# A change to a kernel

A Trainium2 kernel in raw Bass. Each change is traced through the code before it is run; then its result is given, and at the end why.

## The inputs

From the reference program:

~~~python
D_MODEL = 1024
BATCH = 1
SEQ = 256
DEPTH = 2
CHUNK = 64
HEAD_DIM = 64
ROT_DIM = HEAD_DIM // 4
ROPE_THETA = 500000.0
N_HEADS_A = 6
N_HEADS_B = 5
N_HEADS_C = 5
WIDTH_A = N_HEADS_A * HEAD_DIM
WIDTH_B = N_HEADS_B * HEAD_DIM
WIDTH_C = N_HEADS_C * HEAD_DIM
MIX_WIDTH = WIDTH_A + WIDTH_B + WIDTH_C
IDX_HEADS = 8
IDX_DIM = 64
TOPK_MAX = 256
PREV_CHUNKS = 8
BAND = (PREV_CHUNKS + 1) * CHUNK
REL_CLIP = 128
Q_BLOCK = 128
N_BRANCH = 3
FFN_HIDDEN = -(-8 * D_MODEL // (3 * 256)) * 256
RMS_EPS = 1e-6
FORGET_BIAS_LO = 2.0
FORGET_BIAS_HI = 6.0
SPLIT_SIZES = (WIDTH_A, WIDTH_A, WIDTH_A, IDX_HEADS * IDX_DIM, IDX_DIM, IDX_HEADS,
               3 * WIDTH_B, 3 * WIDTH_C, N_HEADS_C, N_BRANCH * D_MODEL)
IN_WIDTH = sum(SPLIT_SIZES)
N_MIXERS = 2
MOBA_HEADS = 16
MOBA_BLOCK = 256
MOBA_TOPK = 3
MOBA_Q_CHUNK = 32
DIL_GROUPS = ((128, 1), (512, 4), (2048, 16))
DIL_HEADS_PER_GROUP = 4
DIL_HEADS = DIL_HEADS_PER_GROUP * len(DIL_GROUPS)
DIL_BLOCK = 128
def setup_inputs(seed=0):
    out = dict(first_inputs(seed))
    for name, value in second_inputs(seed + 1).items():
        if name != "x":
            out[name + "_2"] = value
    return out
def setup_inputs(seed=0):
    import zlib
    import numpy as np
    out = dict(_drawn_inputs(seed))
    spreads = {}
    factors = {'ada_b': 3.32, 'norm1_g': 3.155}
    for name, (base, spread) in spreads.items():
        noise = np.random.default_rng([zlib.crc32(name.encode()), seed]).standard_normal(out[name].shape)
        drawn = base * np.exp(spread * noise) if base else spread * noise
        out[name] = __import__('jax').numpy.asarray(drawn.astype(out[name].dtype))
    for name, factor in factors.items():
        out[name] = (out[name] * factor).astype(out[name].dtype)
    return out
~~~

## The kernel

This version passes the check below. Parts that the changes do not touch are left out, as marked.

~~~python
from contextlib import ExitStack
import numpy as np
import concourse.bass as bass
from concourse import mybir
F32 = mybir.dt.float32
F32R = mybir.dt.float32r
I32 = mybir.dt.int32
ALU = mybir.AluOpType
ACT = mybir.ActivationFunctionType
AX_X = mybir.AxisListType.X
P = 128
S = 256
# ... lines 13 to 27 left out
RMS_EPS, LN_EPS = 1e-6, 1e-5
# ... lines 29 to 49 left out
def proj_pieces(j):
    out = []
    for a, b, d in zip(PROJ_SRC, PROJ_SRC[1:], PROJ_DST):
# ... lines 53 to 58 left out
        else:
            out.append([lo - j * PW, d, hi - lo])
# ... lines 61 to 73 left out
POOLED_AT = (1, 5, 10, 14, 19, 23, 28, 32)
BRANCHES = ((0, "C"), (1, "C"), (0, "B"), (0, "A"), (1, "B"), (1, "A"))
BRANCH_K = {"A": (0, (0, 1, 2)), "B": (3, (0, 1, 2)), "C": (5, (3, 4, 5))}
def constants():
# ... lines 78 to 80 left out
    parts = [("ident", np.eye(P)), ("eps", np.tile(np.array([[RMS_EPS, LN_EPS]]), (P, 1)))]
    rot = DH // 4
    inv = np.float32(500000.0) ** (-np.arange(0, rot, 2, dtype=np.float32) / np.float32(rot))
    parts.append(("inv", np.tile(inv.astype(np.float32)[None], (P, 1))))
    parts += [("causal", np.where(d >= 0, 0.0, NEG))]
    parts += [("band", np.where(k // CHUNK <= (P + p) // CHUNK, 0.0, NEG))]
    parts.append(("tri", np.where(P + p <= np.arange(3 * P)[None, :], 1 / SCALE, 0.0)))
    inv2 = (1.0 / (np.float32(10000.0) ** (np.arange(0, DH, 2, dtype=np.float32) / np.float32(DH)))).astype(np.float32)
    for t in range(NT):
        ang = ((t * P + p).astype(np.float32) * inv2[None]).astype(np.float32).astype(np.float64)
        parts.append((f"cc{t}", np.concatenate([np.cos(ang), np.cos(ang)], 1)))
        parts.append((f"ss{t}", np.concatenate([-np.sin(ang), np.sin(ang)], 1)))
    for g, (window, dil) in enumerate(DIL):
        parts.append((f"dil{g}", np.where((d >= 0) & (d <= window) & (d % dil == 0), 0.0, NEG)))
    at, cols = {}, 0
    for name, a in parts:
        at[name] = (cols, cols + a.shape[1])
        cols += a.shape[1]
    return np.concatenate([a for _, a in parts], 1).astype(np.float32), at
class Signal:
    def __init__(self, sem, name, book):
        self.sem, self.name, self.known, self.new = sem, name, book[0], book[1]
# ... lines 103 to 107 left out
    def at(self, event):
        return self.known[self.name, event] if self.known else 1
def plan():
    chunks, stream = [], []
    count = {"w": 0, "ada": 0, "vec": 0}
    pair = [0]
    def dilated_out(key, cc):
        c = dict(key=key, kind="gemm", pair=pair[0] % 2, ncols=CW, units=[])
        pair[0] += 1
        for k0, step, order in DIL_TILES:
# ... lines 118 to 120 left out
            c["units"].append(u)
        chunks.append(c)
        return c
    def chunk(key, src, row0, ktiles, col0, ncols, steps=None):
        c = dict(key=key, kind="gemm", pair=pair[0] % 2, ncols=ncols, units=[])
        pair[0] += 1
        for k0 in range(0, ktiles, UNIT_K):
# ... lines 128 to 131 left out
            c["units"].append(u)
        chunks.append(c)
        return c
    def tile_chunk(key, tiles):
        c = dict(key=key, kind="gemm", pair=pair[0] % 2, ncols=CW, units=[])
        pair[0] += 1
        for name, l, n in tiles:
            c["units"].append(dict(kind="w", index=count["w"], n=UNIT_K, ncols=CW, src=("tiles", name, l, n)))
            count["w"] += 1
        chunks.append(c)
# ... lines 142 to 146 left out
    def ada(l, c):
        units = []
        for i in range(KT // UNIT_K):
            units.append(dict(kind="ada", index=count["ada"], l=l, c=c, i=i))
            count["ada"] += 1
        return dict(key=("ada", l, c), kind="ada", units=units, bank=FIRST_BANK.get((l, c), c % 2))
    def norm1_g(l, half):
        return vec(("norm1_g", l, half), ("norm1_g", l), half * CW)
    def ada_vecs(l, c):
        vs = [vec(("ada_b", l, c), ("ada_b", l), c * CW)]
        if c in (2, 3):
            vs.append(norm1_g(l, c - 2))
        if c in (8, 9):
            vs.append(vec(("norm2_g", l, c - 8), ("norm2_g", l), (c - 8) * CW))
        return vs
    def put(c, vec_args=None):
        stream.extend(c["units"][:-1])
        if vec_args:
            stream.append(vec(*vec_args))
        stream.append(c["units"][-1])
    def phase(parts, adas, summed=True, lead=0, tail=0, carried=()):
        units = [(l, c, n) for l, c in adas for n in range(KT // UNIT_K)]
        made = {}
        total = sum(2 if args[0][0] == "fft" else -(-args[3] // UNIT_K) for _, args in parts) - lead - tail
        seen = sent = 0
        for vec_args, args in parts:
            done = []
            c = tile_chunk(*args) if args[0][0] == "fft" else chunk(*args)
            for n, u in enumerate(c["units"]):
                if vec_args and n == len(c["units"]) - 1:
                    stream.append(vec(*vec_args))
                stream.append(u)
                seen += 1
                while sent * total < (seen - lead) * len(units) and sent < len(units):
                    l, a, i = units[sent]
                    if i == 0:
                        made[l, a] = ada(l, a)
                    last_ = i == KT // UNIT_K - 1
                    if last_ and summed:
                        stream.extend(ada_vecs(l, a))
                    stream.append(made[l, a]["units"][i])
                    if last_:
                        done.append(made[l, a])
                    sent += 1
            if vec_args == parts[0][0] and args == parts[0][1]:
                chunks.extend(carried)
            if summed:
                chunks.extend(done)
        return list(made.values())
    scale0, shift0, scale1, shift1 = first = [ada(0, c) for c in (2, 0, 3, 1)]
    chunks.extend(first)
    stream.extend(scale0["units"] + shift0["units"])
    for l in range(DEPTH):
        parts = []
        for j in range(N_PROJ):
            n = min(PW, PROJ_W - j * PW)
            parts.append(((("b_in", l, j), ("b_in", l), j * PW, n), (("proj", l, j), ("w_in", l), 0, KT, j * PW, n)))
        if l == 0:
            (vec0, args0), (vec1, args1) = parts[:2]
            c0, c1 = chunk(*args0), chunk(*args1)
            stream.extend(c0["units"][0:2] + scale1["units"][0:2] + c1["units"][0:1] + scale1["units"][2:4] + shift1["units"][0:1])
            stream.extend(c1["units"][1:2] + shift1["units"][1:4])
            for c, v in ((c0, vec0), (c1, vec1)):
# ... lines 210 to 216 stand in the diff
        for cc, b in BRANCHES:
            k0, at = BRANCH_K[b]
            parts.append((None, (("branch", l, cc, b), ("w_branch", l), k0 * P, 3, cc * CW, CW,
                                 [[[(at[0], 0)], [(at[1], 1)]], [[(at[2], 0)]]])))
        late = phase(parts, [(l, 8), (l, 9)] if l == 0 else [], summed=False, tail=4)
        for cc in range(D // CW):
            put(chunk(("wout", l, cc), ("w_out", l), 0, KT, cc * CW, CW))
            if cc == 0:
                for a in late:
                    stream.extend(ada_vecs(*a["key"][1:]))
                chunks.extend(late)
        parts = []
        parts.append((None, (("ffg", l, 0), ("w_ffn_in", l), 0, KT, 0, CW)))
        parts.append((None, (("ffu", l, 0), ("w_ffn_in", l), 0, KT, FFN, CW)))
        for n in range(CW // P, FFN // P):
            parts.append((None, (("fft", l, n), [("w_ffn_tiles", l, n), ("w_ffn_tiles", l, FFN // P + n)])))
        if l + 1 < DEPTH:
            parts.append((None, (("ffo", l, 0), ("w_ffn_out", l), 0, FFN // P, 0, CW)))
            phase(parts, [(l, 10), (l, 11)] + [(l + 1, c) for c in range(5)], lead=SPLIT, tail=9)
        else:
            phase(parts, [(l, 10), (l, 11)], lead=SPLIT, tail=8)
        if l + 1 < DEPTH:
            rest = chunk(("ffo", l, 1), ("w_ffn_out", l), 0, FFN // P, CW, CW)
            gate1 = ada(l + 1, 5)
            for n, u in enumerate(rest["units"]):
                stream.append(u)
                if n % 2 and n // 2 < len(gate1["units"]):
                    if n // 2 == len(gate1["units"]) - 1:
                        stream.extend(ada_vecs(l + 1, 5))
                    stream.append(gate1["units"][n // 2])
            continue
        for cc in range(D // CW):
            put(chunk(("ffo", l, cc), ("w_ffn_out", l), 0, FFN // P, cc * CW, CW))
    stream.extend(vec(("final_g", h), ("final_g",), h * CW) for h in range(2))
    for i in range(2):
        heads = (MOBA_H, DIL_H)[i]
        w = 3 * heads * DH
        for j in range(-(-w // CW)):
            n = min(CW, w - j * CW)
            put(chunk(("qkv", i, j), (("moba_w_qkv", "dil_w_qkv")[i],), 0, KT, j * CW, n))
        for cc in range(2):
            put(dilated_out(("wo", i, cc), cc) if i else chunk(("wo", i, cc), ("moba_w_o",), 0, heads * DH // P, cc * CW, CW))
# ... lines 259 to 267 left out
    for kind in ("ada", "w"):
# ... lines 269 to 271 left out
    for c in chunks:
        place = c["pair"] if c["kind"] == "gemm" else ("ada", c["bank"])
# ... lines 274 to 289 left out
def program(nc, ctx, dram, out, cat, book):
# ... lines 291 to 298 left out
    ada_ring = [i for i in ring if i["kind"] == "ada"]
# ... lines 300 to 312 left out
    def place(name, shape, dt=F32, at=None):
# ... lines 314 to 317 left out
        top.append(offset + size)
# ... lines 319 to 348 left out
        t, at = place(name, shape, at=free_at[0])
# ... lines 350 to 458 left out
    product = signal("product")
    drained = signal("drained")
# ... lines 461 to 493 left out
        return (l, c) not in FIRST_BANK and ADA_HOME[l][c] != "mod"
    def ada_done_by(u):
        if (u["l"], u["c"], u["i"]) in PE_UNITS:
            return ada_multiplied
        return ada_pooled if u["home"] == "mod" else ada_used
    def vec_ready(e, name):
        v = vec_of[name]
        e.wait_ge(vec_in[v["index"] % NV], 16 * (v["index"] // NV + 1))
        return VEC[:, v["index"] % NV, 0:v["ncols"]]
    vectors = [i for i in stream if i["kind"] == "vec"]
    last_unit = {c["key"]: c["units"][-1]["index"] for c in chunks if c["kind"] == "gemm"}
    def freed_by(vec):
        what, *ix = vec["name"]
        if what in ("norm1_g", "norm2_g"):
            return drained, ("ada", ix[0], ix[1] + (2 if what == "norm1_g" else 8))
        if what in ("ada_b", "b_in", "b_gate"):
            return drained, ({"ada_b": "ada", "b_in": "proj", "b_gate": "gate"}[what], *ix)
        return vec_used, vec["name"]
    pooled = [i for i in ada_ring if i["home"] == "mod"]
    low_order = [(u["l"], u["c"]) for u in ada_ring if u["i"] == 0 and in_two(u["l"], u["c"])]
    low_slot = {chunk_: n % 2 for n, chunk_ in enumerate(low_order)}
    block = ctx.enter_context(nc.Block())
    @block.sync
    def _(sp):
        sp.dma_start(COND, dram["c"].rearrange("b (p k) -> (b p) k", p=P)).then_inc(c_in, 16)
        sp.dma_start(CON[:, 0:n_early], dram["constants"][:, 0:n_early]).then_inc(const_in, 16)
        for item in stream:
            if item["kind"] == "vec":
                n = item["index"]
                if n >= NV:
                    signal_, event = freed_by(vectors[n - NV])
                    sp.wait_ge(signal_.sem, signal_.at(event))
                (name, *ix), col0, ncols = item["src"]
                a = dram[name]
                row = (a[ix[0]:ix[0] + 1, :] if ix else a.rearrange("(a n) -> a n", a=1))[:, col0:col0 + ncols]
                sp.dma_start(VEC[:, n % NV, 0:ncols], row.to_broadcast([P, ncols])).then_inc(vec_in[n % NV], 16)
                continue
            old = item["evicts"]
            if item["kind"] == "ada" and item["home"] == "mod" and item["turn"]:
                continue
            if old is not None and old["kind"] == "w":
                sp.wait_ge(lo_ready.sem, lo_ready.at((old["index"], old["n"] - 1)))
            elif old is not None:
# ... lines 537 to 543 stand in the diff
                if (l, c, i) == (0, 4, 0):
                    sp.dma_start(CON[:, n_early:n_const], dram["constants"][:, n_early:n_const]).then_inc(late_const_in, 16)
                if (l, c, i) == (0, 0, 1):
                    for t in range(NT):
                        sp.dma_start(X[:, t, :], dram["x"][0, t * P:(t + 1) * P, :]).then_inc(x_in[t], 16)
                src = dram["ada_w"][l].rearrange("(p k) n -> p k n", p=P)[:, i * UNIT_K:(i + 1) * UNIT_K, c * CW:(c + 1) * CW]
                sp.dma_start(ada_raw(item), src).then_inc(ada_in[item["home"]][item["slot"]], 16)
            else:
                if item["src"][0] == "tiles":
                    _, name, l, tile = item["src"]
                    n, ncols = UNIT_K, CW
                    a = dram[name][l, tile].rearrange("p (k n) -> p k n", k=UNIT_K)
                else:
                    src, row0, n, col0, ncols = item["src"]
                    step = item["step"] if "step" in item else 1
                    a = tile_rows(src)[row0:row0 + ((n - 1) * step + 1) * P, col0:col0 + ncols].rearrange("(k p) n -> p k n", p=P)[:, ::step, :]
                key = item["index"]
                if key == dil_at:
                    sp.wait_ge(masked.sem, masked.at((DEPTH - 1, HI + HB + HC - 1)))
                    a0, b0 = cat["dil0"][0], cat["dil2"][1]
                    sp.dma_start(DILM[:, :, :], dram["constants"][:, a0:b0].rearrange("p (g k) -> p g k", g=3)).then_inc(dil_in, 16)
                sp.dma_start(RAW[:, item["slot"], 0:n, 0:ncols], a).then_inc(raw_in[item["slot"]], 16)
        for t in range(NT):
            if t == 0:
                sp.wait_ge(rows.sem, rows.at(("h", ("end2", 1), 0, 1)))
                sp.dma_start(out[0, 0:P, :], X[:, 0, :]).then_inc(out_in, 16)
                continue
            for half in range(2):
                sp.wait_ge(vec_used.sem, vec_used.at(("ln_mlp_b", 1, half)))
                if half:
                    sp.wait_ge(pool_made.sem, pool_made.at("last rows"))
                sp.dma_start(out[0, P:S, half * CW:(half + 1) * CW], X[:, 1, half * CW:(half + 1) * CW]).then_inc(out_in, 16)
        sp.wait_ge(out_in, 16 * (NT + 1))
    @block.gpsimd
    def _(pool):
        first_gate = by_key["gate", 0, 0]["units"][0]["index"]
        sums_left = list(pooled)
        def modulation_sum(u):
            pool.wait_ge(act_side.sem, act_side.at(("scaled", u["index"])))
            total = MOD[:, u["c"] * CW:(u["c"] + 1) * CW]
            for k in range(UNIT_K):
                kt = u["i"] * UNIT_K + k
                if kt == 0:
# ... lines 587 to 602 left out
        for u in (i for i in ring if i["kind"] == "w"):
# ... lines 604 to 616 left out
            if u["index"] - first_gate in POOLED_AT:
                modulation_sum(sums_left.pop(0))
# ... lines 619 to 625 left out
    def _(pe):
        todo = [c for c in chunks]
        def values_drained(i):
            if i == 0:
                pe.wait_ge(act_side.sem, act_side.at("values"))
            else:
                pe.wait_ge(drained.sem, drained.at(("qkv", i, first_values(i) + 1)))
        def pair_free(c):
# ... lines 634 to 648 left out
            else:
                pe.wait_ge(drained.sem, drained.at(c["before"]))
        def unit(c, i, A, tiles=range(NT), only=None, amid=None):
            u = c["units"][i]
            if i == 0 and tiles[0] == 0 and not only and c["before"] is not None:
# ... lines 654 to 673 left out
            elif i == len(c["units"]) - 1:
                ins.then_inc(product.sem, product.mark(("first tile", c["key"])))
        def tile_free(c, i):
# ... lines 677 to 679 left out
            elif what == "fft" and l == 0:
# ... lines 681 to 684 left out
            elif what == "fft" and i == 0:
                pe.wait_ge(rows.sem, rows.at(("gate tile", l, n)))
            elif what == "fft":
                pe.wait_ge(drained.sem, drained.at(c["before"]))
            elif i == 0:
# ... lines 690 to 707 left out
        def turned_product(key, between=None):
            c = todo.pop(0)
# ... lines 710 to 714 left out
        def ending(A, following=None):
            c = todo.pop(0)
# ... lines 717 to 736 left out
        def beginning(tag, src, ready, A):
            c = todo.pop(0)
# ... lines 739 to 760 left out
        def gemms(A, n=None, until=None):
            while todo and (todo[0]["key"][0] in until or todo[0]["kind"] == "ada"):
                c = todo.pop(0)
                if c["kind"] == "ada":
# ... lines 765 to 779 left out
        def sums():
            while todo and todo[0]["kind"] == "ada":
                ada_sum(todo.pop(0))
        def turn_and_start(tag, src, ready, A, ntiles=KT, turned_before=0, between=None):
            n_groups = -(-ntiles // 2)
            c = todo.pop(0)
            for n in range(n_groups + 1):
                if between and n == 2:
                    ada_sum(between)
                if turned_before <= n < n_groups:
                    turn(tag, src, range(n_groups), n, ready, ntiles)
                if n:
                    pe.wait_ge(turned_lo.sem, turned_lo.at((tag, n - 1)))
                    unit(c, n - 1, A)
        def wide(tag, following):
            c = todo.pop(0)
            for i in range(len(c["units"])):
                pe.wait_ge(turned_lo.sem, turned_lo.at((tag, 0, 1) if i < CW // P // 2 else (tag, "tile", 2 * i + 1)))
                unit(c, i, AT)
            sums()
            ending(AT, following)
        def attention(tag, heads, src, weave, pipe):
            real = lambda h: 0 <= h < len(heads) and heads[h]["kind"] != "I"
            def weigh_pair(h):
                if real(h) and h % 2:
                    bank = BANK[pipe["tp"][h - 1]]
                    pe.wait_ge(p_turned.sem, p_turned.at((tag, h)))
                    values = [heads[h - 1 + n]["v"] for n in range(2)]
                    turned_probs = [pipe["pt"][:, (h - 1 + n) % pipe["n_pt"], :] for n in range(2)]
                    for n in range(2):
                        pe.matmul(bank[n * DH:(n + 1) * DH, 0:S], src[:, 0, values[n]:values[n] + DH], turned_probs[n][:, 0:S], start=True, stop=False)
                    for n in range(2):
                        ins = pe.matmul(bank[n * DH:(n + 1) * DH, P:S], src[:, 1, values[n]:values[n] + DH], turned_probs[n][:, S:S + P], start=False, stop=True)
                    ins.then_inc(headed.sem, headed.mark((tag, h)))
            def turn_head(h):
                if real(h):
                    pe.wait_ge(evened.sem, evened.at((tag, h)))
                    if h % 2 and pipe["tp"][h - 1] == pipe["tp"][h]:
                        pe.wait_ge(p_turned.sem, p_turned.at((tag, h - 1)))
                    elif real(h - 2) and pipe["tp"][h - 2] == pipe["tp"][h]:
                        pe.wait_ge(turned_lo.sem, turned_lo.at((("o", tag), (h - HI) // 2 - 1)))
                    bank = BANK[pipe["tp"][h]]
                    for at, cols in ((0, slice(S, S + P)), (P, slice(0, P)), (2 * P, slice(P, S))):
                        ins = pe.transpose(bank[:, at:at + P], SM[:, h % N_SM, cols], con("ident"))
                    ins.then_inc(p_in_psum.sem, p_in_psum.mark((tag, h)))
            for k in range(len(heads) + pipe["weigh"]):
                h = k - pipe["score"]
                if 0 <= h < len(heads) and h % 2 == 0:
                    pe.wait_ge(qk_turned.sem, qk_turned.at((tag, h // 2)))
                    if h:
                        pe.wait_ge(masked.sem, masked.at((tag, h - 1)))
                    else:
                        pe.wait_ge(drained.sem, drained.at(("ada", tag, (7, 9)[tag])))
                    slot = h // 2 % pipe["n_qk"]
                    kk = KIT[:, :] if heads[h]["kind"] == "I" else pipe["qk"][:, slot, S:2 * S]
                    for n in range(2):
                        rows_ = slice(n * DH, (n + 1) * DH)
                        pe.matmul(score_bank(h + n)[:, 0:S], pipe["qk"][rows_, slot, P:S], kk[rows_, :], start=True, stop=True)
                    for n in range(2):
                        rows_ = slice(n * DH, (n + 1) * DH)
                        pe.matmul(score_bank(h + n)[:, S:S + P], pipe["qk"][rows_, slot, 0:P], kk[rows_, 0:P], start=True, stop=True)\
                            .then_inc(scored.sem, scored.mark((tag, h + n)))
                if k < len(heads) and k % 2 == 0:
                    one, two = heads[k], heads[k + 1]
                    assert one["kind"] == "I" or two["k"] - one["k"] == two["q"] - one["q"] == DH
                    if k >= 2:
                        pe.wait_ge(qk_turned.sem, qk_turned.at((tag, k // 2 - 1)))
                    with_k = one["kind"] != "I" or one["h"] == 0
                    if one["kind"] == "I" and one["h"] == 0:
                        pe.wait_ge(act_side.sem, act_side.at(("keys", tag)))
                    for what, at in (("q", 0), ("k", S))[:2 if with_k else 1]:
                        for t in range(NT):
                            cols = KEY2[:, t, :] if one[what] == two[what] else src[:, t, one[what]:one[what] + 2 * DH]
                            ins = pe.transpose(BANK[TQ][:, at + t * P:at + (t + 1) * P], cols, con("ident"))
                    ins.then_inc(qk_in_psum.sem, qk_in_psum.mark((tag, k // 2)))
                turn_head(k - pipe["turn"])
                weave(k, lambda: weigh_pair(k - pipe["weigh"]))
        def last_attention(i):
            tag, out, heads = ("two", i), ("o2", i), heads_two(i)
            n_pairs = len(heads) // 2
            for _ in range(first_values(i) - 2):
                c = todo.pop(0)
                for n in range(len(c["units"])):
                    unit(c, n, HT)
            keys, *values = (todo.pop(0) for _ in range(3))
            product_ = todo.pop(0)
            assert product_["key"] == ("wo", i, 0)
            def turn_pair(p):
                one, two = heads[2 * p:2 * p + 2]
                assert two["k"] - one["k"] == two["q"] - one["q"] == DH
                pe.wait_ge(drained.sem, drained.at(("qkv", i, (one["k"] + 2 * DH - 1) // CW)))
                if p:
                    pe.wait_ge(qk_turned.sem, qk_turned.at((tag, p - 1)))
                for what, at in (("q", 0), ("k", S)):
                    for t in range(NT):
                        ins = pe.transpose(BANK[TQ][:, at + t * P:at + (t + 1) * P], QKV[:, t, one[what]:one[what] + 2 * DH], con("ident"))
                ins.then_inc(qk_in_psum.sem, qk_in_psum.mark((tag, p)))
            def score_pair(p):
# ... lines 878 to 890 left out
            def turn_probs(p):
# ... lines 892 to 897 left out
                if (i, p) == (0, 2):
                    pe.wait_ge(drained.sem, drained.at(("qkv", i, first_values(i))))
                elif p >= 2:
# ... lines 901 to 938 left out
            lead = (0, 2)[i]
            value_units(0, lead)
            for p in range(1, n_pairs):
                turn_pair(p)
                value_units(lead + p - 1, lead + p)
# ... lines 944 to 993 left out
        scale0, shift0, scale1, shift1 = (todo.pop(0) for _ in range(4))
# ... lines 995 to 1031 left out
        for l in range(DEPTH):
            n1_rows = lambda t, half: (rows, ("h", ("n1", 1), t, half))
            n2_rows = lambda t, half, l=l: (rows, ("h", ("n2", l), t, half))
            if l == 0:
                tag = ("n1", l)
                c0, c1 = todo.pop(0), todo.pop(0)
# ... lines 1038 to 1092 left out
            while todo[0]["key"][0] in ("gate", "branch"):
                todo.pop(0)
# ... lines 1095 to 1098 left out
            ready = lambda g: (drained, ("branch", l, g // 2, "A"))
# ... lines 1100 to 1108 left out
            c = todo.pop(0)
# ... lines 1110 to 1113 left out
            first_turn = lambda l=l: turn_ffn(pe, turned, turned_lo, rows, drained, ("a", l), 0, CW // P, BANK, TQ, TP, O, con)
            for n in range(CW // P, FFN // P):
                turned_product(("fft", l, n), first_turn if n == CW // P else None)
                sums()
            wide(("a", l), (("n1", 1), O, n1_rows) if l + 1 < DEPTH else (("x", 0), X, x_rows(0)))
        for i in range(2):
            beginning(("x", i), X, x_rows(i), HT)
            last_attention(i)
            m_rows = lambda t, half, i=i: (vec_used, ("ln_mix_b", i, half)) if t else (rows, ("h", ("mid", i), 0, half))
            ending(HT, (("m", i), X, m_rows))
            beginning(("m", i), X, m_rows, HT)
            first_turn = lambda i=i: turn_ffn(pe, turned, turned_lo, rows, drained, ("a2", i), 0, CW // P, BANK, TQ, TP, O, con)
            for n in range(CW // P, DFF // P, 2):
                turned_product(("mit", i, n))
                if n == CW // P:
                    first_turn()
            wide(("a2", i), (("x", 1), X, x_rows(1)) if i == 0 else None)
        assert not todo
    def product_ready(e, key):
        c = by_key[key]
        if c["kind"] == "ada":
            e.wait_ge(product.sem, product.at(key))
            return [BANK[SB_[c["bank"]]]]
        e.wait_ge(unit_used.sem, unit_used.at(last_unit[key]))
        return [BANK[2 * c["pair"] + t] for t in range(NT)]
    def tile_product(e, key, i):
        c = by_key[key]
        e.wait_ge(unit_used.sem, unit_used.at(c["units"][i]["index"]))
        return BANK[2 * c["pair"] + i]
    def pair_parts(p):
        if p == 2:
            return (BT[2], 0, DH), (BT[3], DH, P)
        return (((BT[0], BT[1], None, BT[4], BT[5], HT[:, 0], HT[:, 1], HT[:, 2])[p], 0, P),)
    def pair_banks(key):
        return [BANK[2 * by_key[key]["pair"] + t] for t in range(NT)]
    def tile_ready(e, key, t):
        if t == 0:
            e.wait_ge(product.sem, product.at(("first tile", key)))
        else:
            e.wait_ge(unit_used.sem, unit_used.at(last_unit[key]))
        return BANK[2 * by_key[key]["pair"] + t]
    @block.scalar
    def _(act):
# ... lines 1157 to 1162 stand in the diff
            for k in range(UNIT_K):
                kt = u["i"] * UNIT_K + k
                part = ada_raw(u)[:, k, :]
                ins = act.activation(part if kt else total, part, ACT.Copy, scale=COND[:, kt:kt + 1])
            ins.then_inc(act_side.sem, act_side.mark(("scaled", u["index"])))
        def load_pooled(u):
            act.wait_ge(ada_pooled.sem, ada_pooled.at(u["evicts"]["index"]))
            src = dram["ada_w"][u["l"]].rearrange("(p k) n -> p k n", p=P)[:, u["i"] * UNIT_K:(u["i"] + 1) * UNIT_K, u["c"] * CW:(u["c"] + 1) * CW]
            act.dma_start(ada_raw(u), src).then_inc(ada_in["mod"][0], 16)
        def prep(upto):
            while done[0] < min(upto, len(w_units)):
                u = w_units[done[0]]
                s, n, w = u["index"] % NH, u["n"], u["ncols"]
                raw_ready(act, u)
                if u["index"] >= NH:
                    act.wait_ge(unit_used.sem, unit_used.at(u["index"] - NH))
                act.activation(HI_[:, s, 0:n, 0:w], RAW[:, u["slot"], 0:n, 0:w], ACT.Copy)\
# ... lines 1180 to 1186 stand in the diff
        def bring_exp_table():
            act.activation(NMR[:, 0:1], con("eps")[:, 0:1], ACT.Exp)
        def prep_chunk(key, ahead=NH):
            prep(last_unit[key] + 1 + ahead)
        def turn_hi(tag, A, ntiles=KT, order=None, part=slice(None)):
            for m, g in list(enumerate(order or range(-(-ntiles // 2))))[part]:
                n = min(2, ntiles - 2 * g)
                act.wait_ge(turned.sem, turned.at((tag, g)))
                act.activation(A[:, 2 * g:2 * g + n, 0, :], BANK[(TQ, TP)[m % 2]][:, 0:n * S].rearrange("p (k s) -> p k s", k=n),
                               ACT.Copy).then_inc(turned_hi.sem, turned_hi.mark((tag, g)))
        def first_hi(half):
            act.wait_ge(rows.sem, rows.at(("columns", half)))
            g = 2 * half + 1
            act.wait_ge(turned.sem, turned.at((("n1", 0), g)))
            for k in (2 * g, 2 * g + 1):
                part = BANK[TP][:, k % 2 * S:(k % 2 + 1) * S]
                ins = act.activation(part, part, ACT.Identity, scale=GAINED[:, k:k + 1], bias=SHIFT[:, k:k + 1])
            ins.then_inc(act_side.sem, act_side.mark(("whole", half)))
            for g, (signal_, event) in ((2 * half, (rows, ("whole", half))), (2 * half + 1, (act_side, ("whole", half)))):
                act.wait_ge(signal_.sem, signal_.at(event))
                act.activation(HT[:, 2 * g:2 * g + 2, 0, :], BANK[(TQ, TP)[g % 2]][:, :].rearrange("p (k s) -> p k s", k=2), ACT.Copy)\
                    .then_inc(turned_hi.sem, turned_hi.mark((("n1", 0), g)))
        def unit_rows(half):
            act.wait_ge(rows.sem, rows.at("inverse root"))
            cols = slice(half * CW, (half + 1) * CW)
            for t in range(NT):
                ins = act.activation(O[:, t, cols], X[:, t, cols], ACT.Copy, scale=RR[:, t:t + 1])
            ins.then_inc(act_side.sem, act_side.mark(("unit rows", half)))
        def turn_hi_ffn(tag, j, n):
            for t in range(NT):
                act.wait_ge(turned.sem, turned.at((tag, j, t)))
                act.activation(AT[:, 4 * j:4 * j + n, 0, t * P:(t + 1) * P], BANK[(TQ, TP)[t]][:, 0:n * P].rearrange("p (k s) -> p k s", k=n),
                               ACT.Copy).then_inc(turned_hi.sem, turned_hi.mark((tag, j, t)))
        def hidden_hi(tag, n, h):
            act.wait_ge(rows.sem, rows.at((tag, "hidden", n)))
            act.activation(AT[:, n, 0, :], h, ACT.Copy).then_inc(turned_hi.sem, turned_hi.mark((tag, "hidden", n)))
        def turn_hi_tile(tag, A, n):
            t, half = n // 2, n % 2
            act.wait_ge(turned.sem, turned.at((tag, "tile", n)))
            act.activation(A[:, 4 * half:4 * half + 4, 0, t * P:(t + 1) * P],
                           BANK[(TQ, TP)[n % 2]][:, :].rearrange("p (k s) -> p k s", k=4), ACT.Copy)\
                .then_inc(turned_hi.sem, turned_hi.mark((tag, "tile", n)))
# ... lines 1229 to 1232 left out
                act.wait_ge(act_side.sem, act_side.at(("squares", tag, 0)))
            for t in tiles:
                ins = act.activation(SQ[:, t, :], banks[t][:, :] if banks else X[:, t, half * CW:(half + 1) * CW], ACT.Square,
                                     accum_out=STAT[:, 2 * half + t:2 * half + t + 1])
            ins.then_inc(act_side.sem, act_side.mark(("squares", tag, half) if len(tiles) == NT else ("squares", tag, half, *tiles)))
        def keep_rows(tag, half, banks):
            for t in range(NT):
                ins = act.activation(X[:, t, half * CW:(half + 1) * CW], banks[t][:, :], ACT.Copy)
            ins.then_inc(act_side.sem, act_side.mark(("kept", tag, half)))
        def bring_root_table(tag):
            act.activation(NMR[:, 0:1], con("eps")[:, 0:1], ACT.Sqrt).then_inc(act_chain.sem, act_chain.mark(("table", tag)))
        def root(tag, dst, src, eps, scale):
            act.wait_ge(rows.sem, rows.at(("var", tag)))
            act.activation(dst, src, ACT.Sqrt, scale=scale, bias=con("eps")[:, eps:eps + 1])\
                .then_inc(act_side.sem, act_side.mark(("root", tag)))
        def across_norm(key, tag, rms, next_tag):
            m = min(SPLIT, len(by_key[key]["units"]))
            upto = last_unit[key] + 1 + NH - m
            prep(upto)
            if rms:
                act.wait_ge(act_side.sem, act_side.at(("squares", tag, 0)))
                for t in range(NT):
                    ins = act.activation(STAT[:, 4 + t:5 + t], STAT[:, t:t + 1], ACT.Identity, scale=1.0 / D, bias=con("eps")[:, 0:1])
                ins.then_inc(act_side.sem, act_side.mark(("half mean", tag)))
            bring_root_table(tag)
            for t in range(NT):
                if rms:
                    squares(tag, 1, (rows, ("x", key, t)), (t,), pair_banks(key) if tag == "final" else None)
                    act.wait_ge(act_side.sem, act_side.at(("half mean", tag)))
                    act.wait_ge(act_side.sem, act_side.at(("squares", tag, 1, t)))
                    act.activation(RSTD[:, t:t + 1], STAT[:, 2 + t:3 + t], ACT.Sqrt, scale=1.0 / D, bias=STAT[:, 4 + t:5 + t])\
                        .then_inc(act_side.sem, act_side.mark(("root", (tag, t))))
                else:
                    root((tag, t), RSTD[:, t:t + 1], MV[:, 2 * t + 1:2 * t + 2], 1, 1.0)
                for half in range(2):
                    prep(upto + min(m, 2 * t + half + 1))
                    if next_tag is not None:
                        turn_hi_tile(next_tag, HT, 2 * t + half)
        def pair_hi(l, h):
            p = (h - HI) // 2
            act.wait_ge(headed.sem, headed.at((l, h)))
            for part, lo, hi in pair_parts(p):
# ... lines 1275 to 1280 stand in the diff
            ins.then_inc(evened.sem, evened.mark((tag, h)))
        def attention(tag, heads, weave, pipe):
            for k in range(len(heads) + pipe["turn"]):
                weave(k)
                if k < len(heads) and k % 2 == 0:
                    hd, p = heads[k], k // 2
                    bank = BANK[TQ]
                    slot = pipe["qk"][:, p % pipe["n_qk"], :]
                    act.wait_ge(qk_in_psum.sem, qk_in_psum.at((tag, p)))
                    if p >= pipe["n_qk"]:
                        act.wait_ge(scored.sem, scored.at((tag, 2 * (p - pipe["n_qk"]) + 1)))
                    if hd["kind"] == "I":
                        if hd["h"] == 0:
                            act.activation(KIT[:, :], bank[:, S:2 * S], ACT.Copy)\
                                .then_inc(act_chain.sem, act_chain.mark(("kit", tag)))
                        act.activation(slot[:, 0:S], bank[:, 0:S], ACT.Copy)\
                            .then_inc(qk_turned.sem, qk_turned.mark((tag, p)))
                    else:
                        act.activation(slot, bank[:, :], ACT.Copy)\
                            .then_inc(qk_turned.sem, qk_turned.mark((tag, p)))
                if HI <= k - pipe["score"] - 1 < len(heads):
                    even_probs(tag, k - pipe["score"] - 1)
                h = k - pipe["score"]
                if 0 <= h < len(heads) and heads[h]["kind"] == "I":
                    act.wait_ge(scored.sem, scored.at((tag, h)))
                    score = score_bank(h)[:, 0:3 * P]
                    act.activation(score, score, ACT.Relu).then_inc(exped.sem, exped.mark((tag, h)))
                elif 0 <= h < len(heads):
                    act.wait_ge(masked.sem, masked.at((tag, h)))
                    m = 2 * h
                    act.activation(SM[:, h % N_SM, S:S + P], SM[:, h % N_SM, S:S + P], ACT.Exp, bias=NM[:, m:m + 1], scale=-1.0,
                                   accum_out=RS[:, m:m + 1])
                    act.activation(SM[:, h % N_SM, 0:S], SM[:, h % N_SM, 0:S], ACT.Exp, bias=NM[:, m + 1:m + 2], scale=-1.0,
                                   accum_out=RS[:, m + 1:m + 2]).then_inc(exped.sem, exped.mark((tag, h)))
                h = k - pipe["turn"]
                if h >= HI and h % 2:
                    pair_hi(tag, h)
        def last_attention(i):
            tag, heads = ("two", i), heads_two(i)
            units = lambda n: prep(value_unit(i, n) + 1)
            def qk_copy(p):
                act.wait_ge(qk_in_psum.sem, qk_in_psum.at((tag, p)))
# ... lines 1323 to 1446 left out
        for l in range(DEPTH):
# ... lines 1448 to 1457 left out
            for j in range(N_PROJ):
# ... lines 1459 to 1470 left out
                if (l, j) == (1, 0):
                    act.wait_ge(ada_used.sem, ada_used.at(by_key["ada", 1, 5]["units"][-1]["index"]))
                    bias_rows(1)
            first = by_key[("gate", l, 0)]["units"][0]["index"]
            def gate_tanh(j, l=l):
                act.wait_ge(drained.sem, drained.at(("gate", l, j)))
# ... lines 1477 to 1504 left out
            squares(("n2", l), 0, (drained, ("wout", l, 0)), banks=pair_banks(("wout", l, 0)))
# ... lines 1506 to 1526 left out
            squares(following, 0, (drained, ("ffo", l, 0)), banks=pair_banks(("ffo", l, 0)))
# ... lines 1528 to 1554 left out
    def _(dve):
# ... lines 1556 to 1570 left out
        ada_units = [(n, i) for n, i in enumerate(ring) if i["kind"] == "ada" and ada_done_by(i) is ada_used]
        ada_done = [0]
        ada_pending = []
        ada_order = [c["key"] for c in chunks if c["kind"] == "ada"]
        ada_drained = []
        in_two_done = []
        def may_begin(l, c):
            bank = by_key["ada", l, c]["bank"]
            earlier = [key for key in ada_order[:ada_order.index(("ada", l, c))] if by_key[key]["bank"] == bank]
            return not earlier or earlier[-1] in ada_drained
        def ada_upto(n):
            while ada_done[0] < len(ada_units) and ada_units[ada_done[0]][0] < n:
# ... lines 1583 to 1591 left out
                partial = BANK[SB_[by_key["ada", u["l"], u["c"]]["bank"]]][:, :]
# ... lines 1593 to 1606 left out
                if u["i"] == KT // UNIT_K - 1 and in_two(u["l"], u["c"]):
# ... lines 1608 to 1611 left out
                    in_two_done.append(("ada", u["l"], u["c"]))
                    ins = v.tensor_tensor(SUM_LO[:, low_slot[u["l"], u["c"]], :], partial, SUM_HI[:, cols].bitcast(F32), ALU.subtract)
                tell(ins, ada_used, u["index"])
        def ada_drain(key):
# ... lines 1616 to 1619 left out
            ada_drained.append(key)
            name = {2: "norm1_g", 3: "norm1_g", 8: "norm2_g", 9: "norm2_g"}.get(c)
            if name is None:
                tell(v.tensor_tensor(MOD[:, cols], bank[:, :], b, ALU.add), drained, key)
# ... lines 1624 to 1626 left out
            tell(v.scalar_tensor_tensor(MOD[:, cols], bank[:, :], 1.0, g, ALU.add, ALU.mult), drained, key)
# ... lines 1628 to 1634 left out
        def after(key):
            i = order.index(key) + 1
            while i < len(order) and order[i][0] == "ada":
# ... lines 1638 to 1695 left out
        def across_rms(key, gain, factor, tag, coef, shift, next_tag):
# ... lines 1697 to 1703 left out
            def norm(t):
                first, second = pair_banks((*key[:2], 0))[t], pair_banks(key)[t]
                if coef is not None:
                    ins = v.tensor_tensor(second[:, :], X[:, t, CW:2 * CW], MOD[:, coef + CW:coef + 2 * CW], ALU.mult)
                    if t:
                        tell(ins, drained, key)
# ... lines 1710 to 1806 left out
        for l in range(DEPTH):
            if l == 0:
# ... lines 1809 to 1813 left out
                ada_drained.extend(("ada", 0, c) for c in (2, 0, 3, 1))
# ... lines 1815 to 1835 left out
            for j in range(N_PROJ):
# ... lines 1837 to 1844 left out
                tell(ins, drained, key)
# ... lines 1846 to 1888 left out
            def weave(k, l=l):
# ... lines 1890 to 1896 left out
                elif 4 <= k < 4 + HC:
# ... lines 1898 to 1904 left out
            def late(k, pair_out, l=l):
# ... lines 1906 to 1909 left out
                if u > 0 and u % 4 == 0:
# ... lines 1911 to 1915 left out
                    tell(v.tensor_tensor(GATES[:, 1, j * CW:(j + 1) * CW], banks[1][:, :], b, ALU.add), drained, key)
# ... lines 1917 to 1928 left out
            def branch_out(cc, b, l=l):
# ... lines 1930 to 1938 left out
                if b == "C":
                    tell(ins, drained, key)
# ... lines 1941 to 1944 left out
                tell(ins, drained, key)
# ... lines 1946 to 1953 left out
            def add_to_x(key, gain, factor, tag, coef):
# ... lines 1955 to 1962 left out
                tell(ins, drained, key)
# ... lines 1964 to 1977 left out
            tell(ins, drained, kg)
# ... lines 1979 to 1983 left out
            tell(ins, drained, ku)
            after(ku)
            for n in range(CW // P, FFN // P):
# ... lines 1987 to 1999 left out
                if l:
                    tell(both_parts(u, tile_product(dve, key, 1)), drained, key)
# ... lines 2002 to 2014 left out
        def residual(key):
# ... lines 2016 to 2021 left out
            tell(ins, drained, key)
# ... lines 2023 to 2056 left out
        def last_attention(i):
            tag, heads = ("two", i), heads_two(i)
            nh = len(heads)
            def project(j):
# ... lines 2061 to 2079 left out
                tell(ins, drained, key)
# ... lines 2081 to 2198 left out
def turn_ffn(pe, turned, turned_lo, rows, drained, tag, j, n, BANK, TQ, TP, O, con):
    signal_, event = (drained, ("ffu", tag[1], j)) if tag[0] == "a" else (rows, (*tag, j))
# ... lines 2201 to 2241 left out
~~~

## The check

Each version is built for the chip and then run in the instruction-level simulator with its race detector on. The run must end, and the outputs must be finite and agree with the reference within bounds. A version can fail by a data race, a semaphore race, a deadlock, NaN or inf, wrong values, a read of memory that it has not written, or a refusal by the build. The simulator fills memory that was never written with NaN and refuses most reads of bytes that still belong to an earlier tile. The race detector takes semaphore waits and drains, with what follows from them, as order. Queue order serves between TensorE's matmuls and transposes, except in the row-tile case below; on another engine it does not order a compute instruction's write after an earlier compute instruction's read, whatever the distance. It also counts as data races, when nothing orders them, two engines on one PSUM bank and 32-partition quadrant, reads included; two matmuls from different row tiles of one tiling mode into one bank and quadrant; and two Pool instructions in which different Q7 cores both read or both write the same 16 partitions, the cores being counted from each operand's start partition. A wait on an engine's compute instruction covers its earlier compute instructions. Most reads of SBUF or PSUM bytes last written under another tensor's name are refused, padding included.

## Change 1, to the kernel above

~~~diff
--- before.py
+++ after.py
@@ -210,7 +210,7 @@
                 stream.extend((c["units"][2], vec(*v), c["units"][3]))
             phase(parts[2:], [(l, c) for c in (4, 5, 6, 7)])
         else:
-            phase(parts, [(l, c) for c in (6, 7, 8, 9)], lead=9, carried=[gate1])
+            phase(parts, [(l, c) for c in (8, 6, 9, 7)], lead=9, carried=[gate1])
         parts = []
         for j in range(N_GATE):
             parts.append(((("b_gate", l, j), ("b_in", l), GATE + j * CW), (("gate", l, j), ("w_in", l), 0, KT, GATE + j * CW, CW)))
@@ -537,7 +537,7 @@
                 sp.wait_ge(ada_done_by(old).sem, ada_done_by(old).at(old["index"]))
             if item["kind"] == "ada":
                 l, c, i = item["l"], item["c"], item["i"]
-                if (l, c, i) == (1, 6, 0):
+                if (l, c, i) == (1, 8, 0):
                     sp.wait_ge(drained.sem, drained.at(("ffo", 0, 1)))
                 if (l, c, i) in ((0, 10, 0), (1, 10, 0)):
                     sp.wait_ge(unit_used.sem, unit_used.at(last_unit["branch", l, 1, "B"]))
@@ -1157,6 +1157,7 @@
         w_units = [i for i in ring if i["kind"] == "w"]
         done = [0]
         first_gate = by_key["gate", 0, 0]["units"][0]["index"]
+        scaled_later = []
         def scale_pooled(u):
             act.wait_ge(ada_in["mod"][0], 16 * (u["turn"] + 1))
             total = MOD[:, u["c"] * CW:(u["c"] + 1) * CW]
@@ -1180,7 +1181,9 @@
                     .then_inc(hi_ready.sem, hi_ready.mark(u["index"]))
                 done[0] += 1
                 n = u["index"] - first_gate
-                if n in POOLED_AT:
+                if n == POOLED_AT[-2]:
+                    scaled_later.append(pooled[-2])
+                elif n in POOLED_AT:
                     scale_pooled(pooled[POOLED_AT.index(n)])
                 if n - 2 in POOLED_AT[:-1]:
                     load_pooled(pooled[POOLED_AT.index(n - 2) + 1])
@@ -1275,6 +1278,10 @@
                 ins = act.activation(part[lo:hi, 0, :], BANK[ONE["tp"][h - 1]][lo:hi, 0:S], ACT.Copy)
             ins.then_inc(turned_hi.sem, turned_hi.mark((("o", l), p)))
         def even_probs(tag, h):
+            even_rows(tag, h)
+            while scaled_later:
+                scale_pooled(scaled_later.pop())
+        def even_rows(tag, h):
             act.wait_ge(rows.sem, rows.at(("inverse sums", tag, h)))
             for m, cols in ((2 * h, slice(S, S + P)), (2 * h + 1, slice(0, S))):
                 ins = act.activation(SM[:, h % N_SM, cols], SM[:, h % N_SM, cols], ACT.Copy, scale=RR[:, m:m + 1])
~~~

### Trace

1. The diff, hunk by hunk.
   - Hunk 1: the layer 1 projection phase streams modulation chunks as 8, 6, 9, 7 instead of 6, 7, 8, 9. It touches `stream`, `chunks`, the ada ring, the banks `SB_[c % 2]`, `SUM_LO` slots, `VEC` order and `drained` event order.
   - Hunk 2: the SP wait on `("ffo", 0, 1)` moves from unit (1,6,0) to unit (1,8,0).
   - Hunk 3: a new Python list `scaled_later` on the scalar engine.
   - Hunk 4: at n = 28 (`POOLED_AT[-2]`), `scale_pooled(pooled[-2])` is recorded instead of issued. It concerns `act_side`, `MOD` and the pooled raw buffer.
   - Hunk 5: `even_probs` becomes `even_rows` followed by the recorded scaling.

2. Hunk 2. The SP queue walks `stream` in order, and (1,8,0) is now the first ada unit of the phase. Is a later unit of chunk 6, 9 or 7 left unprotected? The same queue has already passed `sp.wait_ge(drained.sem, drained.at(("ffo", 0, 1)))` before any of them. The guard closes.

3. Hunk 1, vectors. `ada_vecs` is placed before the last unit of each chunk. `norm2_g` still travels with chunks 8 and 9. `freed_by` uses the event names `("ada", l, c)`, and `Signal.at` looks up the recorded number, so new counts follow the new order. The `VEC` side closes as far as printed.

4. Hunk 1, low sums. `low_order` is derived from `ada_ring` and `low_slot` is n % 2 over it, so slots keep alternating. `SUM_LO[:, low_slot[...], :]` follows. The definition of the `SUM_HI` columns is left out.

5. Hunk 1, banks. The bank is `FIRST_BANK.get((l, c), c % 2)`. Assuming no layer 1 entry there, the old sequence is 0,1,0,1 and the new one 0,0,1,1. Can chunk 6 start its DVE partial in bank 0 while chunk 8 is undrained? `may_begin` finds the preceding key of the same bank in `ada_order` and demands it in `ada_drained`. `ada_order` comes from `chunks`, which is also reordered. Overwriting is therefore guarded. Whether the postponed units could fill the ring and stop SP depends on lines left out around `ada_upto`; nothing printed shows a cycle.

6. When each chunk ends. The projection width before the gates is 3·384 + 512 + 64 + 8 + 960 + 960 + 5 = 3661. `PW` is left out; if it is 512 there are 8 chunks of 4 units, 32 units. `lead=9` gives total 23 and 16 ada units.
   - The last unit of chunk 8 (sent = 3): 69 < 16x, so x = 5, seen = 14, inside projection 3.
   - The last unit of chunk 9 (sent = 11): 253 < 16x, so x = 16, seen = 25, inside projection 6.
   - The last unit of chunk 7 (sent = 15): 345 < 16x, so x = 22, seen = 31, inside projection 7.
   Whatever `PW` is, chunk 7 is the last in the list. `chunks.extend(done)` puts ("ada",1,7) last of the four, after ("ada",1,9).

7. Who names the last modulation chunk by number? The TensorE attention has:
   `pe.wait_ge(drained.sem, drained.at(("ada", tag, (7, 9)[tag])))`
   It stands before the first score matmuls, h = 0. For tag 0 the phase is (4,5,6,7), whose last chunk is 7. For tag 1 the old phase ended in 9. In both cases the wait covered the last drain, and so every earlier one on the same engine. The diff leaves the tuple alone. For tag 1 it now waits for chunk 9 while chunk 7 is drained later.

8. What those matmuls write. After the wait, `pe.matmul(score_bank(h + n)[:, 0:S], ...)` runs for n = 0 and 1. `score_bank` itself is left out. The wait on an ada drain at h = 0, replaced by `masked` of the previous head at every later pair, marks score banks as ones that ada products also occupy. Chunk 9 and chunk 7 both use `SB_[1]`, and DVE drains chunk 7 through `bank[:, :]` in `v.tensor_tensor(MOD[:, cols], bank[:, :], b, ALU.add)`. TensorE's own product for chunk 7 precedes in its queue; the DVE read of that bank is what needs a wait.

9. Does another wait cover the drain of chunk 7? At h = 0 TensorE also waits for `qk_turned.at((tag, 0))`, produced by ScalarE after `qk_in_psum`. The transposes behind that wait for `act_side.at(("keys", tag))`. If the ScalarE keys wait for a DVE instruction issued after the drain of chunk 7, completion of that later instruction covers the drain. If DVE rotates the rows first and drains the last ada product afterwards, nothing orders them. Those DVE lines (1837 to 1888) and the "keys" producer are left out. The explicit ada wait sits beside the keys wait in the passing code, which fits a drain that the keys do not cover, but does not prove it.

10. If uncovered, the consequence is a TensorE write to a bank and quadrants that VectorE is reading. The Trainium skill's PSUM page says that two engines on one bank and 32-partition quadrant at once raise PSUM_COLLISION, without arbitration. The detector counts the pair as a race even if timing separates them.

11. Hunks 4 and 5, cycle question. `pooled` has eight units to match `POOLED_AT`, so `pooled[-2]` is index 6, the same unit that n = 28 selected. At n = 30 the code runs `load_pooled(pooled[7])`, which waits `ada_pooled.at(pooled[6])`. GpSimd signals that only after `pool.wait_ge(act_side.sem, act_side.at(("scaled", ...)))`. If `prep` passed from 28 to 30 without an `even_probs`, ScalarE would wait on itself.

12. Where 28 lies. Six gate chunks of 4 units are 0 to 23; branch chunks have 2 units each, so 28 and 29 are branch (0,"B"), and 30 starts (0,"A"). ScalarE attention calls `weave(k)` and then, each k in range, `even_probs(tag, k - pipe["score"] - 1)`. A weave that prepares one or two units per k has a flush between 28 and 30. The step size of `weave` is left out; no printed line shows a crossing.

13. The longer GpSimd pause. It stalls at `modulation_sum` until ScalarE flushes. `even_rows` waits for `("inverse sums", tag, h)` of an attention head, while units from 29 on belong to a branch product prepared ahead. TensorE would have to need unit 29 before scoring that head for a cycle; nothing printed shows that. The delayed scaling touches the same `MOD` columns and raw buffer, still before the `scaled` mark that GpSimd awaits. `even_rows` is defined before any call executes, and the list empties on pop, so layer 1 and the last attentions add nothing.

14. Weighing. The deferred scaling has a possible deadlock that unseen weave steps decide and that the flush at each head likely avoids. The stronger fault is the unchanged `(7, 9)[tag]`: in layer 1 it names the third of four drains, leaving the VectorE read of chunk 7's product in `SB_[1]` without its guard against the score matmuls. An unseen DVE order behind "keys" could still close it. The forecast is a PSUM data race at the start of layer 1 attention, with a pass as the main alternative.

Verdict before the run: it fails with a data race (chance of passing: 36 in 100).

### Result

The version failed with a data race.

~~~text
PsumBankConflict: PSUM bank conflict (core 0): PE WRITE(bank5) and the earlier DVE READ(bank5) both use PSUM bank 5, partitions 0-31, and nothing orders them: the earlier instruction is DVE instruction #670 and engine PE is only synchronized with DVE instructions through #669.
Prior Instruction I-16503 : DVE TensorTensor wait:S[product]>=24 out=[dt.float32@mod_rows_66_set+3584:[[6144, 128], [1, 512]]] in=[dt.float32@bank5_set:[[512, 128], [1, 512]], dt.float32@row_vectors_58_set+2048:[[2560, 128], [1, 512]]] op=AluOpType.add  update:S[drained]++1
Current Instruction I-6456 :  PE Matmult out=[dt.float32@bank5_set:[[512, 128], [1, 256]]] in=[dt.float32@idx_keys_turned_71_set+16384:[[256, 64], [1, 256]], dt.float32@qk_turned_70_set+65664:[[1024, 64], [1, 128]]] start_tensor_calc=True stop_tensor_calc=True tile_size=(64, 128) tile_position=(64, 0) 
~~~

## Trying a fix

Step 7 found this. The offset 3584 in the message is 7·512, so DVE #670 drains chunk 7 from bank 5. The PE matmul is covered only through #669, because `(7, 9)[tag]` awaits chunk 9. The wait must name chunk 7 in both layers.

~~~diff
--- before.py
+++ after.py
@@ -830,5 +830,5 @@
                         pe.wait_ge(masked.sem, masked.at((tag, h - 1)))
                     else:
-                        pe.wait_ge(drained.sem, drained.at(("ada", tag, (7, 9)[tag])))
+                        pe.wait_ge(drained.sem, drained.at(("ada", tag, 7)))
                     slot = h // 2 % pipe["n_qk"]
                     kk = KIT[:, :] if heads[h]["kind"] == "I" else pipe["qk"][:, slot, S:2 * S]
~~~

Chunk 7 ends the list in both layers, so its drain covers the earlier ones, and DVE #670 falls under the wait. A deadlock would need that drain to sit behind work awaiting these scores, yet the message calls it the earlier instruction. What remains is a left-out line that still assumes chunk 9 comes last, or a hidden fault around the deferred scaling. The layer 0 path likely ran already, so a pass is favoured. Chance of passing: 80 in 100.

The patched version passed the check.

The run confirms that waiting on chunk 7 supplies the missing order; the patched version was not run on a chip. It cures the fault and gives up none of the change. "must name chunk 7" is too strong: ending hunk 1's tuple with 9 would have restored the old guard. #669 need not be chunk 9's drain: by step 6, projection 7's lies between. The deferred scaling passed, but no run tested it alone.

## Why change 1 failed

The deciding rule comes from the check: two engines on one PSUM bank and 32-partition quadrant need an order between them. Before the change, chunk 9 was the last of the four drains, and a wait on an engine's compute instruction covers its earlier compute instructions. The Trainium skill's PSUM page says an overlap is not arbitrated and mostly gives the reader wrong data, so a chip would be harmed whenever the two overlap in time (not run).

The trace in hindsight. The forecast before the run was right, and steps 7 and 10 decided it.

Step 6 recounts correctly: width 3661 before the gates, 32 − 9 = 23, and seen = 14, 25 and 31. It assumed `PW` = 512, but the order of the chunks does not need that.

Steps 5, 8, 9, 12 and 13 leaned on left-out lines. The first result settles steps 8 and 9: the score matmul does share a bank with chunk 7's product, and neither the keys wait nor `qk_turned` covers its drain. The possible deadlock of steps 11 to 13 does not occur in the patched version, which keeps the deferred scaling.

To carry over. When a list of drained products is reordered, find every wait that names one of them as the last of its group, and check that this wait, or another one, still covers the last read of each PSUM bank before that bank is written again.
